# A change to a kernel

A Trainium2 kernel in raw Bass. Each change is traced through the code before it is run; then its result is given, and at the end why.

## The inputs

From the reference program:

~~~python
D_MODEL = 2048
BATCH = 1
SEQ = 256
DEPTH = 1
HEAD_DIM = 64
N_MIX_HEADS = D_MODEL // HEAD_DIM
A_HEADS = 3 * N_MIX_HEADS // 8
B_GROUPS = N_MIX_HEADS // 4
C_HEADS = N_MIX_HEADS - A_HEADS - B_GROUPS
A_WIDTH = A_HEADS * HEAD_DIM
B_WIDTH = B_GROUPS * HEAD_DIM
C_WIDTH = C_HEADS * HEAD_DIM
D_MIX = A_WIDTH + B_WIDTH + C_WIDTH
DILATED_PATTERNS = ((128, 1), (512, 4), (2048, 16))
BLOCK = 128
REL_BUCKETS = 32
REL_MAX_DISTANCE = 2048
CHUNK = 128
W_LORA = 64
A_LORA = 64
G_LORA = 256
C_LORA = W_LORA + A_LORA + G_LORA
C_IN_COLS = 3 * C_WIDTH + C_LORA
RWKV_GN_EPS = 64e-5
MEM_TOKENS = 256
MEM_HEADS = 4
MEM_HEAD_DIM = 128
MEM_INNER = MEM_HEADS * MEM_HEAD_DIM
D_FF = 5632
CONV_WIDTH = 3
IN_COLS = 3 * A_WIDTH + 2 * B_WIDTH + C_IN_COLS
NORM_EPS = 1e-6
NEG_INF = -1e30
DEPTH_2 = 2
HEAD_DIM_2 = 128
WINDOW = 128
RMS_EPS = 1e-6
NEG_INF_2 = -1e30
SWA_HEADS = 8
SWA_KV_HEADS = 2
SWA_WIDTH = SWA_HEADS * HEAD_DIM_2
SWA_KV_WIDTH = SWA_KV_HEADS * HEAD_DIM_2
def setup_inputs(seed=0):
    out = dict(first_inputs(seed))
    for name, value in second_inputs(seed + 1).items():
        if name != "x":
            out[name + "_2"] = value
    return out
def setup_inputs(seed=0):
    import zlib
    import numpy as np
    out = dict(_drawn_inputs(seed))
    spreads = {}
    factors = {'rwkv_a0': 3.366,
     'rwkv_k_k': 8.0,
     'rwkv_ln_bias': 8.0,
     'ffn_conv_b': 7.701,
     'norm_g_2': 8.0,
     'swa_sink_2': 8.0,
     'mla_q_norm_2': 8.0,
     'mla_w_uq_2': 3.237,
     'mla_kv_norm_2': 8.0,
     'diff_lambda_2': 2.766,
     'diff_subln_2': 8.0,
     'final_norm_2': 2.865}
    for name, (base, spread) in spreads.items():
        noise = np.random.default_rng([zlib.crc32(name.encode()), seed]).standard_normal(out[name].shape)
        drawn = base * np.exp(spread * noise) if base else spread * noise
        out[name] = jnp.asarray(drawn.astype(out[name].dtype))
    for name, factor in factors.items():
        out[name] = (out[name] * factor).astype(out[name].dtype)
    return out
~~~

## The kernel

This version passes the check below. Parts that the changes do not touch are left out, as marked.

~~~python
from contextlib import ExitStack
import math
import numpy as np
import concourse.bass as bass
from concourse import mybir
F32 = mybir.dt.float32
F32R = mybir.dt.float32r
I32 = mybir.dt.int32
ALU = mybir.AluOpType
ACT = mybir.ActivationFunctionType
AX = mybir.AxisListType
P = 128
S = 256
TB = S // P
D = 2048
# ... lines 16 to 23 left out
FB = D_FF // P
# ... lines 25 to 28 left out
LAYERS = 2
# ... lines 30 to 42 left out
class Steps:
    def __init__(self, chain, pe="", act="", dve="", pool=""):
# ... lines 45 to 47 left out
        for i, names in enumerate((pe, act, dve, pool)):
# ... lines 49 to 55 left out
class Stage:
    def __init__(self, count, name, src, groups, tok=None, ch=None, n_cols=512, units=4, kb=4,
                 wide=None):
        self.name, self.src, self.groups, self.tok, self.ch = name, src, groups, tok, ch
        self.n_cols, self.units, self.kb, self.n = n_cols, units, kb, kb * n_cols
        self.U, self.G = count["unit"], count["group"]
        count["unit"] += units * groups
# ... lines 63 to 69 stand in the diff
    def parity(self, g):
        return (self.G + g) % 2
    def wide_bank(self, g):
        return (self.wide + 4 * g) % 8
# ... lines 74 to 87 left out
def lanes_of(n_lanes, lengths):
    left, jobs, nxt = [0] * n_lanes, [[] for _ in range(n_lanes)], 0
# ... lines 90 to 98 left out
def hybrid_two_blocks(nc, I, out):
    with ExitStack() as ctx:
        def sb(name, shape, dt=F32):
            return ctx.enter_context(nc.sbuf_tensor(name, shape, dt))
        def new(name):
            return ctx.enter_context(nc.semaphore(name))
# ... lines 105 to 115 left out
        arena = sb("arena", [P, ARENA])
# ... lines 117 to 124 left out
        PS = ctx.enter_context(nc.psum_tensor("PS", [P, 8, 512], F32))
# ... lines 126 to 137 left out
        def ar(at, *dims):
            return view(arena, at, dims)
# ... lines 140 to 155 left out
        SQUARES = 4096
# ... lines 157 to 161 left out
        FF_JUNK, Y_FF = 14336, 16128
# ... lines 163 to 166 left out
        y, y_ff = ar(0, TB, D), ar(Y_FF, TB, D)
        squares = ar(SQUARES, TB, D)
# ... lines 169 to 173 left out
        ln_gain = cat[:, 1, 0:B_W]
        k_mem, q_mem, o_mem = ar(K_MEM, M_H, S), ar(Z_C, M_H, S), ar(Z_C + 1024, TB, M_I)
        v_mem = ar(V_MEM, TB, M_I)
        landed = [new(f"landed{j}") for j in range(4)]
# ... lines 178 to 185 stand in the diff
            new(n) for n in ("ident_in", "params_in", "exch_in", "rel_in", "rel_out", "rel_back", "x_in", "sgu_in", "masks_in",
                             "lora_in", "g_up_in", "ln_in", "gains_in", "pos_in", "small_in", "final_in", "out_done"))
        count = dict(unit=0, group=0, added=FB // 2)
        def w_cols(w, col0, stride=512, n_cols=512):
            v = w.rearrange("(k p) n -> p k n", p=P)
            return lambda g, j: v[:, 4 * j:4 * j + 4, bass.ds(g * stride + col0, n_cols)]
# ... lines 192 to 195 left out
        ST_MEM_K = Stage(count, "mem_k", w_cols(I["mem_wkv"][0], 0), 1, ch=(0, 512))
# ... lines 197 to 205 left out
        ST_OUT = Stage(count, "w_out", w_cols(I["w_out"][0], 0), 4, tok=(0, 512))
        ST_MEM_Q = Stage(count, "mem_q", w_cols(I["mem_wq"][0], 0), 1, ch=(0, 512))
        ST_MEM_O = Stage(count, "mem_o", lambda g, j: mem_o_rows[:, :, g * 512:(g + 1) * 512], 4, tok=(0, 512), units=1)
        ST_UP = Stage(count, "ffn_up", lambda g, j: tuple(w_up[:, 4 * j:4 * j + 4, bass.ds(g * S + a, S)]
                                                          for a in (0, D_FF)), FB // 2, ch=(0, 512), wide=0)
        ST_DOWN = Stage(count, "ffn_down", w_cols(I["ffn_w_down"][0], 0), 4, tok=(0, 512), units=FB // 4)
        ST2 = []
        for layer in range(LAYERS):
# ... lines 214 to 222 left out
        class Group:
# ... lines 224 to 232 left out
            def unit(self, k):
                return self.plus(2 * self.st.units, self.first + k)
            def slot_filled(self, j):
                return self.plus(8 * self.st.units, 16 * ((self.first + j) // 4 + 1))
            def number(self, k):
                return self.plus(2, self.st.G + self.c + k)
        def end_of(st):
            return Group(st, st.groups - 1)
        def load_units(sp, q, first=0, end=None):
            st = q.st
            for j in range(first, end or st.units):
                slot = (q.first + j) % 4
                if q.first + j >= 4:
                    sp.wait_ge(lo_made, q.unit(j - 3))
# ... lines 247 to 255 left out
        def split_hi(act, q, j):
# ... lines 257 to 260 left out
            if q.first + j >= 2:
                act.wait_ge(unit_used, q.unit(j - 1))
            act.activation(w_hi[:, slot % 2, :st.n], raw[:, slot, :st.n], ACT.Copy).then_inc(hi_made, 1)
        def split_lo(dve, q, j):
            st, slot = q.st, (q.first + j) % 4
            dve.wait_ge(hi_made, q.unit(j + 1))
            dve.tensor_tensor(w_lo[:, slot % 2, :st.n], raw[:, slot, :st.n], w_hi[:, slot % 2, :st.n].bitcast(F32),
                              ALU.subtract).then_inc(lo_made, 1)
        def evac_scalar(act, q):
            act.wait_ge(unit_used, q.unit(q.st.units))
            q.st.scalar_evac(act, q)
        def evac_vector(dve, q):
            dve.wait_ge(unit_used, q.unit(q.st.units))
            q.st.vector_evac(dve, q)
        def group_scalar(act, q, before=None, made=0):
# ... lines 276 to 284 left out
            if before is not None and before.st.scalar_end:
                before.st.scalar_end(act, before)
        def group_vector(dve, q, before=None, made=0, between=iter(())):
            st = q.st
            for j in range(st.units):
# ... lines 290 to 293 left out
                if j == min(1, st.units - 1) and before is not None:
                    evac_vector(dve, before)
                if j == 2 and before is not None and before.st.vector_mid:
                    before.st.vector_mid(dve, before)
                yield
# ... lines 299 to 310 stand in the diff
            if q.st.vector_end:
                q.st.vector_end(dve, q)
        def products_scalar(act, st, before=None, made=0, more=False, opening=None, ahead=None, ends=True):
            for g in range(st.groups):
                yield from opening if opening and g == 0 else group_scalar(act, Group(st, g), before, 0 if g else made)
                before = Group(st, g)
# ... lines 317 to 325 stand in the diff
                    next(scale, None)
                else:
                    yield from group_vector(dve, Group(st, g), before, 0 if g else made, scale)
                before = Group(st, g)
# ... lines 330 to 336 stand in the diff
            return pe.matmul(ps, l_lo, r_hi, start=False, stop=stop, skip_group_check=skip)
        def multiply(pe, q, j, row=None):
            st, bank, slot = q.st, (2 * q.parity, 2 * q.parity + 1), (q.first + j) % 2
            if j == 0 and st.G + q.c >= 2:
                late = 0 if st.wide == 0 and q.c == 0 and q.i is None else -1
                pe.wait_ge(act_evac, q.number(late))
                pe.wait_ge(dve_evac, q.number(late))
            pe.wait_ge(lo_made, q.unit(j + 1))
            wh = w_hi[:, slot, :st.n].rearrange("p (k n) -> p k n", k=st.kb)
            wl = w_lo[:, slot, :st.n].rearrange("p (k n) -> p k n", k=st.kb)
            end = st.units * st.kb - 1
            last = None
            if st.tok:
                c0, n = st.tok
                at_once = bool(st.ch)
                for t in range(TB):
                    for k in range(st.kb):
                        kk = j * st.kb + k
                        o = PS[:, bank[1], t * n:(t + 1) * n] if at_once else PS[:, bank[t], :n]
                        hi, lo = st.left(kk) if st.left else (h_hi[:, kk, :], h_lo[:, kk, :])
# ... lines 357 to 362 stand in the diff
                    if row and c == 1:
                        scale_row_tensor(pe, row, ROW_BANK)
                    if row and q.bank + c == ROW_BANK:
                        pe.wait_ge(row.dve, row["row"])
# ... lines 367 to 384 left out
            last.then_inc(unit_used, 1)
        def products_tensor(pe, st, opening=None, row=None):
# ... lines 387 to 394 left out
        def plain_evac(st, dst_a, dst_b):
            def scalar(act, q):
                d = dst_a(q.g)
                act.activation(d, PS[:, 2 * q.parity, :size(d)], ACT.Copy).then_inc(act_evac, 1)
            def vector(dve, q):
                d = dst_b(q.g)
                dve.tensor_copy(d, PS[:, 2 * q.parity + 1, :size(d)]).then_inc(dve_evac, 1)
            st.scalar_evac, st.vector_evac = scalar, vector
        def scaled_evac(st, dst_a, dst_b, scale):
            def scalar(act, q):
                d = dst_a(q.g)
                act.wait_ge(scale.pool, scale["rstd"])
                act.activation(d, PS[:, 2 * q.parity, :size(d)], ACT.Copy, scale=scale.rstd[:, 0:1]).then_inc(act_evac, 1)
            def vector(dve, q):
                d = dst_b(q.g)
                dve.wait_ge(scale.pool, scale["rstd"])
                dve.tensor_scalar(d, PS[:, 2 * q.parity + 1, :size(d)], scale.rstd[:, 1:2], None, ALU.mult)\
                   .then_inc(dve_evac, 1)
            st.scalar_evac, st.vector_evac = scalar, vector
        def scaled_to_channels(st, at, blk0, scale):
            def half(g, b):
                return blocks_in(arena[:, bass.ds(g * 1024 + (at + blk0 * S + 512 * b), 512)], 2)
            def scalar(act, q):
                act.activation(half(q.g, 0), blocks_in(PS[:, 2 * q.parity, :], 2), ACT.Copy).then_inc(act_evac, 1)
            def vector(dve, q):
# ... lines 420 to 422 left out
                dve.wait_ge(act_evac, q.number(1))
                dve.tensor_tensor(half(q.g, 0), half(q.g, 0), row, ALU.mult).then_inc(dve_evac, 1)
# ... lines 425 to 435 left out
        def scaled_wide_evac(st, dst, scale):
# ... lines 437 to 439 left out
            def scalar(act, q):
                act.activation(blocks_in(dst(q.g), n), wide_sums(q, 0, 0, n), ACT.Copy).then_inc(act_evac, 1)
            def vector(dve, q):
                d = blocks_in(dst(q.g), n)
                dve.wait_ge(act_evac, q.number(1))
                dve.tensor_tensor(d, d, wide_sums(q, 1, 0, n), ALU.add).then_inc(added, 1)
                dve.wait_ge(scale.dve, scale["row"])
                dve.wait_ge(added, st.added0 + q.c + 1)
                dve.tensor_tensor(d, d, scale.row.unsqueeze(1).to_broadcast([P, n, S]), ALU.mult).then_inc(dve_evac, 1)
            st.scalar_evac, st.vector_evac = scalar, vector
        def wide_evac(st, dst):
            n = st.ch[1] // P
            def scalar(act, q):
                act.activation(blocks_in(dst(q.g), n), wide_sums(q, 0, 0, n), ACT.Copy).then_inc(act_evac, 1)
            def vector(dve, q):
                d = blocks_in(dst(q.g), n)
                dve.wait_ge(act_evac, q.number(1))
                dve.tensor_tensor(d, d, wide_sums(q, 1, 0, n), ALU.add).then_inc(dve_evac, 1)
# ... lines 458 to 464 left out
        def bc_scalar(act, q):
            act.activation(ar(Z_C, 512), PS[:, 2 * q.parity, :], ACT.Copy).then_inc(act_evac, 1)
        def bc_vector(dve, q):
            dve.tensor_copy(z_b[:, :, 768:1024], PS[:, 2 * q.parity + 1, :].rearrange("p (t n) -> p t n", t=TB))\
               .then_inc(dve_evac, 1)
# ... lines 470 to 472 left out
        def vb_scalar(act, q):
            bank = PS[:, 2 * q.parity, :]
            act.activation(z_v[:, 0, 512:768], bank[:, 0:256], ACT.Copy)
            act.activation(z_b[:, 0, 0:256], bank[:, 256:512], ACT.Copy).then_inc(act_evac, 1)
        def vb_vector(dve, q):
            bank = PS[:, 2 * q.parity + 1, :]
            dve.tensor_copy(z_v[:, 1, 512:768], bank[:, 0:256])
            dve.tensor_copy(z_b[:, 1, 0:256], bank[:, 256:512]).then_inc(dve_evac, 1)
# ... lines 481 to 485 left out
        def sandwich(st, ssq4, sums0):
            def chunk(a, t, g):
                return a[:, t, bass.ds(g * 512, 512)]
            def ga(g):
                return gains[:, bass.ds(g * 512, 512)]
            def scalar(act, q):
                bank = PS[:, 2 * q.parity, :]
                act.activation(chunk(squares, 0, q.g), bank, ACT.Square, accum_out=ssq4[:, 0, bass.ds(q.g, 1)])
                act.activation(chunk(cat, 0, q.g), bank, ACT.Copy).then_inc(act_evac, 1)
            def vector(dve, q):
                bank = PS[:, 2 * q.parity + 1, :]
                dve.tensor_tensor(chunk(y, 1, q.g), bank, ga(q.g), ALU.mult)
                dve.tensor_copy(chunk(cat, 1, q.g), bank).then_inc(dve_evac, 1)
            def scalar_end(act, q):
                act.wait_ge(dve_evac, q.number(1))
                act.activation(chunk(squares, 1, q.g), chunk(cat, 1, q.g), ACT.Square,
                               accum_out=ssq4[:, 1, bass.ds(q.g, 1)]).then_inc(squared, 1)
# ... lines 503 to 510 stand in the diff
            def ga(g):
                return gains[:, bass.ds(g * 512, 512)]
            def scalar(act, q):
                bank = PS[:, 2 * q.parity, :]
                act.activation(chunk(0, q.g), bank, ACT.Copy)
                act.activation(ar(FF_JUNK, 512), bank, ACT.Square, accum_out=ssq4[:, 0, bass.ds(q.g, 1)])\
                   .then_inc(act_evac, 1)
            def vector(dve, q):
                dve.tensor_copy(chunk(1, q.g), PS[:, 2 * q.parity + 1, :]).then_inc(dve_evac, 1)
            def scalar_end(act, q):
                act.wait_ge(dve_evac, q.number(1))
                act.activation(ar(FF_JUNK + 512, 512), chunk(1, q.g), ACT.Square,
                               accum_out=ssq4[:, 1, bass.ds(q.g, 1)]).then_inc(squared, 1)
            def vector_end(dve, q):
                dve.wait_ge(act_evac, q.number(1))
# ... lines 526 to 532 stand in the diff
        sandwich_in_place(ST_DOWN, ssq4[2], 8)
        minus_half = col(1)
        bias_job = Steps(Chain(new, "bias"), pe="rows", dve="half one copied")
        norm_chain, turn_chain = Chain(new, "norm"), Chain(new, "turn")
        CHUNKS = (slice(0, 512), slice(512, 1024), slice(1024, 2048))
# ... lines 538 to 541 left out
        def add_job():
            j = Steps(norm_chain, dve="sum mean x00 x01 x10 x11", pool="rstd")
            j.rstd = col(2)
            return j
        def added_norm_job(add):
            j = Steps(norm_chain, act="sq a0 a1 a2", dve="sum mean b0 b1 b2", pool="rstd")
# ... lines 548 to 553 left out
        def sums_vector(dve, j):
            dve.tensor_reduce(j.rstd, j.ssq.rearrange("p (t g) -> p t g", t=TB), AX.X, ALU.add).then_inc(j.dve, 1)
            dve.wait_ge(j.dve, j["sum"])
# ... lines 557 to 560 left out
        def changed_scalar(act, j, src, scaled):
            if j.add:
                for t, h in HALVES:
                    act.wait_ge(j.add.dve, j.add[f"x{t}{h}"])
                    last = act.activation(half_row(scaled, t, h), half_row(src, t, h), ACT.Square,
                                          accum_out=j.ssq[:, 2 * t + h:2 * t + h + 1])
# ... lines 567 to 602 left out
        def quarters_vector(dve, j, y=y):
            for c in range(4):
                for t in range(TB):
                    last = dve.scalar_tensor_tensor(out=x[:, t, quarter(c)], in0=y[:, t, quarter(c)],
                                                    scalar=j.rstd[:, t:t + 1], in1=x[:, t, quarter(c)], op0=ALU.mult,
                                                    op1=ALU.add)
                last.then_inc(j.dve, 1)
                yield
        def squares_scalar(act, j):
            for c in range(4):
                act.wait_ge(j.add.dve, j.add[f"x{c}"])
                for t in range(TB):
                    last = act.activation(cat[:, t, quarter(c)], x[:, t, quarter(c)], ACT.Square,
                                          accum_out=j.ssq[:, 4 * t + c:4 * t + c + 1])
# ... lines 617 to 619 left out
        def mean_vector(dve, j, ssq):
            dve.tensor_reduce(j.rstd, ssq, AX.X, ALU.add).then_inc(j.dve, 1)
            dve.wait_ge(j.dve, j["sum"])
            dve.tensor_scalar(j.rstd, j.rstd, 1.0 / D, EPS, ALU.mult, ALU.add).then_inc(j.dve, 1)
# ... lines 624 to 644 left out
        def rows_scalar(act, j, src, scaled):
            act.activation(scaled[:, 0, :], src[:, 0, :], ACT.Square, accum_out=j.ssq[:, 0:1]).then_inc(j.act, 1)
# ... lines 647 to 652 left out
        def rows_vector(dve, j, src, scaled):
            dve.scalar_tensor_tensor(out=scaled[:, 1, :], in0=src[:, 1, :], scalar=1.0, in1=src[:, 1, :], op0=ALU.mult,
                                     op1=ALU.mult, accum_out=j.ssq[:, 1:2]).then_inc(j.dve, 1)
# ... lines 656 to 708 left out
        def opening_tensor(pe, st, j, block, ready=None):
# ... lines 710 to 718 left out
        def opening_scalar(act, st, j, gain=None, rows=iter(()), made=1):
# ... lines 720 to 731 left out
        def opening_vector(dve, st, j, gain=None, rows=iter(()), made=1):
# ... lines 733 to 744 left out
        def unscaled_opening_scalar(act, st, j, gain, squares=iter(()), made=1):
# ... lines 746 to 762 left out
        def unscaled_opening_vector(dve, st, j, gain, quarters=iter(()), made=1):
# ... lines 764 to 788 left out
        def add_vector(dve, j, ssq, y=y):
            dve.tensor_reduce(j.rstd, ssq, AX.X, ALU.add).then_inc(j.dve, 1)
            dve.wait_ge(j.dve, j["sum"])
# ... lines 792 to 834 left out
        def prepare_vector(dve):
            for n, k0 in enumerate(SHIFTS):
                diff, z = ar(CAT + (A_W + B_W) * (n % 2), 3, S), zc[:, k0:k0 + 3, :]
                if n == 0:
                    dve.wait_ge(act_evac, ST_VB.G)
                    dve.wait_ge(dve_evac, ST_VB.G)
# ... lines 841 to 862 left out
        def square_vector(dve, src1, junk1, ssq):
            return dve.scalar_tensor_tensor(out=junk1, in0=src1, scalar=1.0, in1=src1, op0=ALU.mult, op1=ALU.mult,
                                            accum_out=ssq[:, 1:2])
# ... lines 866 to 891 left out
        def gating_scalar(act):
# ... lines 893 to 898 left out
            act.wait_ge(act_evac, ST_B1.G1)
            act.wait_ge(dve_evac, ST_B1.G1)
# ... lines 901 to 1040 left out
        def recur_tensor(pe, j):
# ... lines 1042 to 1047 left out
            if j.first:
                pe.wait_ge(lora_in, 48)
                pe.wait_ge(prep.act, prep["vt2"])
                pe.wait_ge(act_evac, ST_V0.G1)
                pe.wait_ge(dve_evac, ST_V0.G1)
# ... lines 1053 to 1148 left out
        def recur_scalar(act, j):
# ... lines 1150 to 1158 left out
            act.activation(u0, kk, ACT.Square).then_inc(j.act, 1)
# ... lines 1160 to 1310 left out
        def finish_tensor(pe, j, made, bank, at=0):
# ... lines 1312 to 1325 left out
        def finish_scalar(act, j, made, sq):
# ... lines 1327 to 1329 left out
            act.activation(rows2(sq), yt_b, ACT.Square).then_inc(j.act, 1)
# ... lines 1331 to 1333 left out
        def finish_vector(dve, j, made, bank, mean, var, sq, vb_, at0=0, gates_made=None):
# ... lines 1335 to 1411 left out
        def dilated_tensor(pe, j):
# ... lines 1413 to 1416 left out
            if h < 2:
                pe.wait_ge(rel_back, 16)
                pe.wait_ge(act_evac, ST_V0.G1)
                pe.wait_ge(dve_evac, ST_V0.G1)
# ... lines 1421 to 1442 left out
        def dilated_scalar(act, j):
# ... lines 1444 to 1447 left out
            for t_, (o, n) in enumerate(DILATED):
                act.activation(p_[:, o:o + n], PS[:, bank, o:o + n], ACT.Exp, bias=nm[:, t_:t_ + 1], scale=0.125,
                               accum_out=den[:, t_:t_ + 1]).then_inc(j.act, 1)
# ... lines 1451 to 1481 left out
        def attention_norm_scalar(act, j):
# ... lines 1483 to 1485 left out
            act.activation(attention_junk(0), cat[:, 0, 0:A_W], ACT.Square, accum_out=j.ssq[:, 0:1]).then_inc(j.act, 1)
# ... lines 1487 to 1562 left out
        def heads(lanes, n, name, pairs, scale, v, put, put_steps, bias=None, sink=None, put_act=""):
# ... lines 1564 to 1617 left out
        def head_scalar(act, j):
# ... lines 1619 to 1622 left out
            act.wait_ge(j.dve, j["neg1"] if job["sink"] is not None else j["neg"])
            for t_ in range(TB):
                act.activation(p_[:, t_ * S:(t_ + 1) * S], src[:, t_ * S:(t_ + 1) * S], ACT.Exp, bias=nm[:, t_:t_ + 1],
                               scale=mem_pos[:, t_:t_ + 1] if job["name"] == "mem" else job["scale"],
                               accum_out=den[:, t_:t_ + 1]).then_inc(j.act, 1)
# ... lines 1628 to 1652 left out
                dve.tensor_scalar(nm, nm, job["scale"], job["sink"], ALU.mult, ALU.max).then_inc(j.dve, 1)
# ... lines 1654 to 1660 left out
                    dve.tensor_scalar(nm, nm, -job["scale"], None, ALU.mult).then_inc(j.dve, 1)
# ... lines 1662 to 1691 left out
        def mem_starts(pe):
            pe.wait_ge(act_evac, ST_MEM_Q.G1)
            pe.wait_ge(dve_evac, ST_MEM_Q.G1)
# ... lines 1695 to 1702 left out
        def up_scalar(act, q):
            if q.c >= 2:
                act.wait_ge(gated_made, q.plus(2, q.c - 1))
            act.activation(rows_up[:, q.parity, :, :], wide_sums(q, 0), ACT.Copy).then_inc(act_evac, 1)
        up_scale = []
        def up_vector(dve, q):
            scale, = up_scale
            dve.wait_ge(act_evac, q.number(1))
            up = rows_up[:, q.parity, :, :]
            dve.tensor_tensor(up, up, wide_sums(q, 1), ALU.add).then_inc(added, 1)
            dve.wait_ge(scale.dve, scale["row"])
            dve.wait_ge(added, q.plus(2, q.c + 1))
            dve.tensor_tensor(up, up, scale.row.unsqueeze(1).to_broadcast([P, 4, S]), ALU.mult).then_inc(dve_evac, 1)
        def conv_scalar(act, q):
            act.wait_ge(dve_evac, q.number(1))
# ... lines 1718 to 1721 left out
            last.then_inc(first_tap, 1)
        def conv_vector(dve, q):
            dve.wait_ge(first_tap, q.plus(2, q.c + 1))
            for back in (1, 2):
                if back == 2:
                    dve.wait_ge(taps, q.plus(4, 2 * q.c + 1))
# ... lines 1728 to 1733 left out
                last.then_inc(taps, 1)
        def gate_scalar(act, q):
            act.wait_ge(taps, q.plus(4, 2 * q.c + 2))
            act.activation(conv[:, q.parity, 0:2, :], conv[:, q.parity, 0:2, :], ACT.Gelu_apprx_tanh).then_inc(gelu_made, 1)
        def gate_vector(dve, q):
            dve.wait_ge(gelu_made, q.plus(2, q.c + 1))
            dve.tensor_tensor(act_ff[:, bass.ds(q.g * (2 * S), 2 * S)],
                              conv[:, q.parity, 0:2, :].rearrange("p c n -> p (c n)"),
                              conv[:, q.parity, 2:4, :].rearrange("p c n -> p (c n)"), ALU.mult).then_inc(gated_made, 1)
        ST_UP.scalar_evac, ST_UP.vector_evac = up_scalar, up_vector
        ST_UP.scalar_mid, ST_UP.vector_mid = conv_scalar, conv_vector
        ST_UP.scalar_end, ST_UP.vector_end = gate_scalar, gate_vector
# ... lines 1746 to 1788 left out
        ST_DOWN.left = down_left
        def down_first_tensor(pe):
            for j in range(ST_DOWN.units):
                pe.wait_ge(ff_lo, j + 1)
                multiply(pe, Group(ST_DOWN, 0), j)
                yield
        def down_first_scalar(act):
            before = end_of(ST_UP)
            for j in range(ST_DOWN.units):
                act.wait_ge(gated_made, 2 * j + 2)
                if j == FF_EARLY // 4:
                    act.wait_ge(unit_used, ST_UP.U1)
                act.activation(down_hi(j), gated_blocks(j), ACT.Copy).then_inc(ff_hi, 1)
# ... lines 1802 to 1809 left out
        def down_first_vector(dve):
            before = end_of(ST_UP)
            for j in range(ST_DOWN.units):
                dve.wait_ge(ff_hi, j + 1)
                dve.tensor_tensor(ff_lo_blocks[:, 4 * j:4 * j + 4, :], gated_blocks(j), down_hi(j).bitcast(F32),
                                  ALU.subtract).then_inc(ff_lo, 1)
# ... lines 1816 to 1909 left out
        def kv_evac(st, scale):
            def scalar(act, q):
                act.wait_ge(scale.pool, scale["rstd"])
                for t in range(TB):
                    last = act.activation(ztok[:, t, AV:AV + 256], PS[:, 2 * q.parity + 1, t * 256:(t + 1) * 256], ACT.Copy,
                                          scale=scale.rstd[:, t:t + 1])
                last.then_inc(act_evac, 1)
            def vector(dve, q):
                dve.wait_ge(scale.dve, scale["row"])
                dve.tensor_tensor(ar(ZT + 8 * S, 2, S), blocks_in(PS[:, 2 * q.parity, :], 2),
                                  scale.row.unsqueeze(1).to_broadcast([P, 2, S]), ALU.mult).then_inc(dve_evac, 1)
            st.scalar_evac, st.vector_evac = scalar, vector
        def out2_scalar(act, q):
            act.activation(y2[:, bass.ds(q.g * 512, 512)], PS[:, 2 * q.parity, :], ACT.Copy).then_inc(act_evac, 1)
        def out2_vector(dve, q):
            xs = x[:, 1, bass.ds(q.g * 512, 512)]
            dve.tensor_tensor(xs, xs, PS[:, 2 * q.parity + 1, :], ALU.add).then_inc(dve_evac, 1)
        def out2_vector_end(dve, q):
# ... lines 1928 to 1939 stand in the diff
                        act.wait_ge(gained, 12 + 4 * layer + q.c + 1)
                    last = act.activation(ar(X_JUNK + 512 * t, 512), x[:, t, bass.ds(q.g * 512, 512)], ACT.Square,
                                          accum_out=ssq[:, 4 * t + q.g:4 * t + q.g + 1])
                last.then_inc(x_squared, 1)
            return scalar_end
        rows_norm = []
# ... lines 1946 to 1951 stand in the diff
            scaled_to_tokens(st["tok"], ztok, AG, scale)
            scaled_evac(st["tok_end"], lambda g: ztok[:, 0, AG + 2048:AG + 2240],
                        lambda g: ztok[:, 1, AG + 2048:AG + 2240], scale)
            scaled_to_channels(st["c_qk"], ZT, 10, scale)
            scaled_to_tokens(st["c_vg"], ztok, CV, scale)
        gate_chain, rank_chain, diff_chain = Chain(new, "gates"), Chain(new, "ranks"), Chain(new, "subln")
# ... lines 1958 to 1962 left out
        for layer in range(LAYERS):
            L2.append(dict(
                gates=Steps(gate_chain, act="g0 g1 g2 exp", dve="m0 m1 sum lam subln"),
# ... lines 1966 to 1971 left out
        def gates_scalar(act, layer):
            g = L2[layer]["gates"]
            yield
            for n, (g0, wide) in enumerate(((AG, 512), (AG + 512, 512), (BG, 512))):
                if n == 0:
                    act.wait_ge(act_evac, ST2[layer]["tok_end"].G1)
                    act.wait_ge(dve_evac, ST2[layer]["tok_end"].G1)
# ... lines 1979 to 1983 left out
            act.wait_ge(g.dve, g["sum"])
# ... lines 1985 to 2040 left out
        def ranks_scalar(act, layer):
# ... lines 2042 to 2044 left out
            for (c0, nb, gname, dst), n in zip(RANKS, "qk"):
                wd = nb * P
                if n == "q":
                    act.wait_ge(act_evac, ST2[layer]["tok_end"].G1)
                    act.wait_ge(places.act, places["sin"])
                act.activation(ar(QR, wd), ztok[:, 0, c0:c0 + wd], ACT.Square,
                               accum_out=L2[layer][n + "ss"][:, 0:1]).then_inc(r.act, 1)
# ... lines 2052 to 2069 left out
        def ranks_vector(dve, layer):
            r = L2[layer]["ranks"]
            yield
            for (c0, nb, gname, dst), n in zip(RANKS, "qk"):
                wd, ss, rs = nb * P, L2[layer][n + "ss"], L2[layer][n + "rs"]
                if n == "q":
                    dve.wait_ge(dve_evac, ST2[layer]["tok_end"].G1)
                    dve.wait_ge(act_evac, ST2[layer]["tok_end"].G1)
# ... lines 2078 to 2137 left out
        def put_diff_scalar(act, j):
            h, second = j.job["h"] // 2, j.job["h"] % 2
            ssq = L2[j.job["layer"]]["ssq"]
            if second:
                for t_ in range(TB):
                    act.wait_ge(j.dve, j[f"put{t_}"])
                    act.activation(sd(P * (4 * t_ + h), P), diff_out[:, t_, h * P:(h + 1) * P], ACT.Square,
                                   accum_out=ssq[:, 4 * t_ + h:4 * t_ + h + 1]).then_inc(j.act, 1)
# ... lines 2146 to 2148 left out
        def second_heads(layer):
            def starts(pe):
                st, g, r = ST2[layer], L2[layer]["gates"], L2[layer]["ranks"]
                pe.wait_ge(act_evac, st["c_vg"].G1)
                pe.wait_ge(dve_evac, st["c_vg"].G1)
# ... lines 2154 to 2261 left out
        add_out = quarters_add_job()
        n_memq, t_memq = scale_job(add_out, dve="sum mean pos neg"), turn_job()
        t_o = turn_job(M_H, single=False)
        add_mem = quarters_add_job()
        n_ffn, t_ffn = scale_job(add_mem, FF_ROW, FF_TILE), turn_job()
        up_scale.append(n_ffn)
        add_ffn = quarters_add_job()
        n_l, t_l, t_mixed = [], [], []
        for layer in range(LAYERS):
# ... lines 2271 to 2304 left out
        def out_opening_scalar(act):
            ends = late_scalar(act)
# ... lines 2307 to 2326 left out
        def out_opening_vector(dve):
            ends = late_vector(dve)
# ... lines 2329 to 2350 left out
            split_lo(dve, Group(ST_OUT, 0), 3)
# ... lines 2352 to 2360 left out
        def outputs_ready(layer):
            def ready(pe, k):
                if k % 4 == 0:
                    pe.wait_ge(gained, 12 + 4 * (layer - 1) + k // 4 + 1)
# ... lines 2365 to 2373 stand in the diff
        def mem_scale_steps(dve):
            j = n_mem
            dve.scalar_tensor_tensor(out=cat[:, 1, :], in0=mem_rows[:, 1, :], scalar=1.0, in1=mem_rows[:, 1, :],
                                     op0=ALU.mult, op1=ALU.mult, accum_out=j.ssq[:, 1:2]).then_inc(j.dve, 1)
# ... lines 2378 to 2392 left out
        def layer_scale(dve, layer):
            if layer:
                dve.wait_ge(x_squared, 4 * layer)
# ... lines 2396 to 2465 left out
        def _(act):
# ... lines 2467 to 2474 left out
            run(products_scalar(act, ST_MEM_K, more=True,
                                opening=unscaled_opening_scalar(act, ST_MEM_K, t_mem, gain_of("g_src"), made=0)))
            act.activation(cat[:, 0, :], mem_rows[:, 0, :], ACT.Square, accum_out=n_mem.ssq[:, 0:1]).then_inc(mem_squared, 1)
# ... lines 2478 to 2486 left out
            act.dma_start(hankel, bass.AP(I["scratch"].tensor, 0, [[1, P], [384, A_H], [1, S]])).then_inc(rel_back, 16)
# ... lines 2488 to 2501 left out
            run(products_scalar(act, ST_OUT, opening=out_opening_scalar(act), ahead=ST_MEM_Q))
            run(products_scalar(act, ST_MEM_Q, opening=unscaled_opening_scalar(act, ST_MEM_Q, t_memq, gain_of("g_mem"),
# ... lines 2504 to 2506 left out
            split_hi(act, Group(ST_MEM_O, 0), 0)
            for n in range(2):
                turn_pair_scalar(act, t_o, n)
            run(products_scalar(act, ST_MEM_O, made=1, ahead=ST_UP))
            up_scalar_program(act, unscaled_opening_scalar(act, ST_UP, t_ffn, gain_of("g_ffn"), squares_scalar(act, n_ffn)))
            run(products_scalar(act, ST_DOWN, opening=down_first_scalar(act), ahead=ST2[0]["q"]))
            for layer in range(LAYERS):
                st = ST2[layer]
                squares = end_scalar(act, end_of(ST2[layer - 1]["out"])) if layer else squares_scalar(act, n_l[layer])
                if layer == 0:
                    act.wait_ge(add_ffn.dve, add_ffn["sum"])
                    act.dma_start(pos_i[:, 0:S], bcast("positions_2", 0, S)).then_inc(pos_in, 16)
                    for t_ in range(TB):
                        act.dma_start(pos_i[:, S + t_:S + t_ + 1], bass.AP(I["positions_2"].tensor, t_ * P, [[1, P], [1, 1]]))\
                           .then_inc(pos_in, 16)
                    act.dma_start(ar(INV, L2_HALF), bcast("inv_freq", 0, L2_HALF)).then_inc(pos_in, 16)
                opening = unscaled_opening_scalar(act, st["q"], t_l[layer], gain_of(f"g_l{layer}"), squares)
                fill = places_scalar(act) if layer == 0 else iter(())
                weave(products_scalar(act, st["q"], more=True, opening=opening), fill)
# ... lines 2526 to 2531 left out
                run(products_scalar(act, st["kv"], before=end_of(st["q"]), more=True))
                run(products_scalar(act, st["tok"], before=end_of(st["kv"]), more=True))
                run(products_scalar(act, st["tok_end"], before=end_of(st["tok"]), more=True))
# ... lines 2535 to 2538 left out
                act.wait_ge(act_evac, st["c_vg"].G1)
                act.wait_ge(dve_evac, st["c_vg"].G1)
# ... lines 2541 to 2545 left out
                run(products_scalar(act, st["out"], opening=opening_scalar(act, st["out"], t_mixed[layer]),
                                    ahead=next_q(layer), ends=layer == LAYERS - 1))
# ... lines 2548 to 2552 left out
        def _(dve):
# ... lines 2554 to 2557 left out
            run(products_vector(dve, ST_MEM_K, more=True,
                                opening=unscaled_opening_vector(dve, ST_MEM_K, t_mem, gain_of("g_src"), made=0),
# ... lines 2560 to 2564 left out
            run(products_vector(dve, ST_BC, more=True, opening=opening_vector(dve, ST_BC, t_x, gain_of("g_mix"))))
            run(products_vector(dve, ST_C, before=end_of(ST_BC), more=True))
            run(products_vector(dve, ST_CE, before=end_of(ST_C), more=True))
            run(products_vector(dve, ST_VB, before=end_of(ST_CE), more=True))
            fill = prepare_vector(dve)
            weave(products_vector(dve, ST_B1, before=end_of(ST_VB), more=True), fill)
            fill = together(fill, gating_vector(dve))
            weave(products_vector(dve, ST_QK, before=end_of(ST_B1), more=True), fill)
            weave(products_vector(dve, ST_V0, before=end_of(ST_QK)), fill)
            run(fill)
            dve.tensor_scalar(one_minus_ka, params[:, PARAM_AT["k_a"]:PARAM_AT["k_a"] + CB], -1.0, 1.0, ALU.mult,
                              ALU.add).then_inc(rk_start.dve, 1)
            mixer(dve, recur_vector, side_vector)
            run(products_vector(dve, ST_OUT,
# ... lines 2579 to 2586 stand in the diff
            run(products_vector(dve, ST_MEM_Q, more=True,
                                opening=unscaled_opening_vector(dve, ST_MEM_Q, t_memq, gain_of("g_mem"), quarters)))
            mem_scale_vector(dve)
            last_vector(dve, end_of(ST_MEM_Q))
            on_all_lanes(dve, lane_vector, mem_lanes)
            split_lo(dve, Group(ST_MEM_O, 0), 0)
            for n in range(2):
                turn_pair_vector(dve, t_o, n)
# ... lines 2595 to 2602 stand in the diff
            up_vector_program(dve, unscaled_opening_vector(dve, ST_UP, t_ffn, gain_of("g_ffn"), quarters),
                              scale_vector(dve, n_ffn))
# ... lines 2605 to 2616 stand in the diff
                fill = places_vector(dve) if layer == 0 else iter(())
                weave(products_vector(dve, st["q"], more=True, opening=opening, scale=layer_scale(dve, layer)), fill)
                run(fill)
                run(products_vector(dve, st["kv"], before=end_of(st["q"]), more=True))
                run(products_vector(dve, st["tok"], before=end_of(st["kv"]), more=True))
                run(products_vector(dve, st["tok_end"], before=end_of(st["tok"]), more=True))
                fill = together(gates_vector(dve, layer), ranks_vector(dve, layer))
                weave(products_vector(dve, st["c_qk"], before=end_of(st["tok_end"]), more=True), fill)
                weave(products_vector(dve, st["c_vg"], before=end_of(st["c_qk"])), fill)
# ... lines 2626 to 2628 left out
                for j in lanes_end(lanes2[layer]):
                    dve.wait_ge(j.act, j.act1)
                dve.tensor_scalar(ssq, ssq, 1.0 / P, EPS, ALU.mult, ALU.add).then_inc(d.dve, 1)
                lanes_made(dve, lanes2[layer])
# ... lines 2633 to 2639 stand in the diff
            dve.wait_ge(final.pool, final["rstd"])
            for t, h in HALVES:
                dve.scalar_tensor_tensor(out=half_row(cat, t, h), in0=half_row(x, t, h), scalar=final.rstd[:, t:t + 1],
                                         in1=final_gain[:, h * (D // 2):(h + 1) * (D // 2)], op0=ALU.mult, op1=ALU.mult)\
                   .then_inc(final.dve, 1)
        @block.gpsimd
        def _(pool):
# ... lines 2647 to 2650 left out
            pool.wait_ge(unit_used, ST_V0.U1)
# ... lines 2652 to 2679 left out
        def _(sp):
# ... lines 2681 to 2695 left out
            sp.wait_ge(unit_used, ST_V0.U1)
# ... lines 2697 to 2716 left out
            sp.wait_ge(add_out.dve, add_out["x3"])
# ... lines 2718 to 2720 left out
            sp.wait_ge(add_mem.dve, add_mem["x3"])
# ... lines 2722 to 2790 left out
~~~

## The check

Each version is built for the chip and then run in the instruction-level simulator with its race detector on. The run must end, and the outputs must be finite and agree with the reference within bounds. A version can fail by a data race, a semaphore race, a deadlock, NaN or inf, wrong values, a read of memory that it has not written, or a refusal by the build. The simulator fills memory that was never written with NaN and refuses most reads of bytes that still belong to an earlier tile.

## Change 1, to the kernel above

~~~diff
--- before.py
+++ after.py
@@ -63,7 +63,7 @@
         count["group"] += groups
         self.U1, self.G1 = count["unit"], count["group"]
         self.wide = wide
-        self.left = None
+        self.left = self.early = self.scalar_last = self.vector_last = None
         self.scalar_mid = self.vector_mid = self.scalar_end = self.vector_end = None
     def unit(self, g):
         return self.U + self.units * g
@@ -178,8 +178,8 @@
         right_landed = [new(f"right_landed{j}") for j in range(4)]
         hi_made, lo_made, unit_used, act_evac, dve_evac, squared, gained = (
             new(n) for n in ("hi_made", "lo_made", "unit_used", "act_evac", "dve_evac", "squared", "gained"))
-        x_squared, added, first_tap, taps, gelu_made, gated_made, ff_hi, ff_lo = (
-            new(n) for n in ("x_squared", "added", "first_tap", "taps", "gelu_made", "gated", "ff_hi", "ff_lo"))
+        first_rows, x_squared, added, first_tap, taps, gelu_made, gated_made, ff_hi, ff_lo = (
+            new(n) for n in ("first_rows", "x_squared", "added", "first_tap", "taps", "gelu_made", "gated", "ff_hi", "ff_lo"))
         mem_in = [new(f"mem_in{c}") for c in range(4)]
         (ident_in, params_in, exch_in, rel_in, rel_out, rel_back, x_in, sgu_in, masks_in, lora_in, g_up_in, ln_in, gains_in,
          pos_in, small_in, final_in, out_done) = (
@@ -299,12 +299,18 @@
             if before is not None and before.st.vector_end:
                 before.st.vector_end(dve, before)
         def last_scalar(act, q):
+            if q.st.scalar_last:
+                q.st.scalar_last(act, q)
+                return
             evac_scalar(act, q)
             if q.st.scalar_mid:
                 q.st.scalar_mid(act, q)
             if q.st.scalar_end:
                 q.st.scalar_end(act, q)
         def last_vector(dve, q):
+            if q.st.vector_last:
+                q.st.vector_last(dve, q)
+                return
             evac_vector(dve, q)
             if q.st.vector_mid:
                 q.st.vector_mid(dve, q)
@@ -317,9 +323,8 @@
             if ahead:
                 split_hi(act, Group(ahead, 0), 0)
             if not more:
-                (last_scalar if ends else evac_scalar)(act, before)
-        def products_vector(dve, st, before=None, made=0, more=False, opening=None, ahead=None, scale=iter(()),
-                            ends=True):
+                (last_scalar if ends else before.st.scalar_first)(act, before)
+        def products_vector(dve, st, before=None, made=0, more=False, opening=None, ahead=None, scale=iter(())):
             for g in range(st.groups):
                 if opening and g == 0:
                     yield from opening
@@ -330,7 +335,7 @@
             if ahead:
                 split_lo(dve, Group(ahead, 0), 0)
             if not more:
-                (last_vector if ends else evac_vector)(dve, before)
+                last_vector(dve, before)
         def three_pass(pe, ps, l_hi, l_lo, r_hi, r_lo, start, stop, skip=False):
             pe.matmul(ps, l_hi, r_hi, start=start, stop=False, skip_group_check=skip)
             pe.matmul(ps, l_hi, r_lo, start=False, stop=False, skip_group_check=skip)
@@ -357,6 +362,8 @@
                         last = three_pass(pe, o, hi[:, t * P:(t + 1) * P], lo[:, t * P:(t + 1) * P],
                                           wh[:, k, c0:c0 + n], wl[:, k, c0:c0 + n], kk == 0 and not (at_once and t),
                                           kk == end, at_once)
+                    if t == 0 and st.early is not None and q.c == st.groups - 1 and j == st.units - 1:
+                        last.then_inc(first_rows, 1)
             if st.wide is not None:
                 c0, n = st.ch
                 for c in range(n // P):
@@ -503,8 +510,20 @@
             def vector_end(dve, q):
                 dve.wait_ge(act_evac, q.number(1))
                 dve.tensor_tensor(chunk(y, 0, q.g), chunk(cat, 0, q.g), ga(q.g), ALU.mult).then_inc(gained, 1)
+            def scalar_last(act, q):
+                act.wait_ge(first_rows, st.early)
+                scalar(act, q)
+                act.wait_ge(unit_used, q.unit(q.st.units))
+                act.activation(chunk(squares, 1, q.g), PS[:, 2 * q.parity + 1, :], ACT.Square,
+                               accum_out=ssq4[:, 1, bass.ds(q.g, 1)]).then_inc(squared, 1)
+            def vector_last(dve, q):
+                vector_end(dve, q)
+            def vector_rest(dve):
+                q = end_of(st)
+                dve.tensor_tensor(chunk(y, 1, q.g), PS[:, 2 * q.parity + 1, :], ga(q.g), ALU.mult).then_inc(dve_evac, 1)
+                dve.wait_ge(dve_evac, q.number(1))
             st.scalar_evac, st.vector_evac, st.scalar_end, st.vector_end = scalar, vector, scalar_end, vector_end
-            st.sums1 = sums0 + 4
+            st.scalar_last, st.vector_last, st.vector_rest = scalar_last, vector_last, vector_rest
         def sandwich_in_place(st, ssq4, sums0):
             def chunk(t, g):
                 return y_ff[:, t, bass.ds(g * 512, 512)]
@@ -526,7 +545,24 @@
                 dve.tensor_tensor(chunk(0, q.g), chunk(0, q.g), ga(q.g), ALU.mult)
                 dve.wait_ge(squared, sums0 + q.c + 1)
                 dve.tensor_tensor(chunk(1, q.g), chunk(1, q.g), ga(q.g), ALU.mult).then_inc(gained, 1)
+            def scalar_last(act, q):
+                act.wait_ge(first_rows, st.early)
+                scalar(act, q)
+                act.wait_ge(unit_used, q.unit(q.st.units))
+                act.wait_ge(squared, sums0 + q.c)
+                act.activation(ar(FF_JUNK + 512, 512), PS[:, 2 * q.parity + 1, :], ACT.Square,
+                               accum_out=ssq4[:, 1, bass.ds(q.g, 1)]).then_inc(squared, 1)
+            def vector_last(dve, q):
+                dve.wait_ge(act_evac, q.number(1))
+                dve.tensor_tensor(chunk(0, q.g), chunk(0, q.g), ga(q.g), ALU.mult).then_inc(gained, 1)
+            def vector_rest(dve):
+                q = end_of(st)
+                dve.tensor_tensor(chunk(1, q.g), PS[:, 2 * q.parity + 1, :], ga(q.g), ALU.mult).then_inc(dve_evac, 1)
+                dve.wait_ge(dve_evac, q.number(1))
             st.scalar_evac, st.vector_evac, st.scalar_end, st.vector_end = scalar, vector, scalar_end, vector_end
+            st.scalar_last, st.vector_last, st.vector_rest = scalar_last, vector_last, vector_rest
+        for n, early in enumerate([ST_OUT, ST_MEM_O, ST_DOWN] + [s["out"] for s in ST2]):
+            early.early = n + 1
         ssq4 = [col(TB * 4).rearrange("p (t g) -> p t g", t=TB) for _ in range(3)]
         sandwich(ST_OUT, ssq4[0], 0)
         sandwich(ST_MEM_O, ssq4[1], 4)
@@ -1928,12 +1964,22 @@
             dve.wait_ge(act_evac, q.number(1))
             xs = x[:, 0, bass.ds(q.g * 512, 512)]
             dve.tensor_tensor(xs, xs, y2[:, bass.ds(q.g * 512, 512)], ALU.add).then_inc(gained, 1)
+        def out2_scalar_first(act, q):
+            act.wait_ge(first_rows, q.st.early)
+            out2_scalar(act, q)
+        def out2_vector_last(dve, q):
+            out2_vector_end(dve, q)
+            dve.wait_ge(unit_used, q.unit(q.st.units))
+            out2_vector(dve, q)
+        def out2_scalar_last(act, q):
+            out2_scalar_first(act, q)
+            q.st.scalar_end(act, q)
         def squares_of(layer):
             def scalar_end(act, q):
                 ssq = rows_norm[layer].ssq
                 if layer or q.c:
                     act.wait_ge(x_squared, 4 * layer + q.c)
-                for t in (1, 0):
+                for t in (0, 1) if q.c == q.st.groups - 1 else (1, 0):
                     if t:
                         act.wait_ge(dve_evac, q.number(1))
                     else:
@@ -1946,6 +1992,8 @@
         for layer, st in enumerate(ST2):
             st["out"].scalar_end = squares_of(layer)
             st["out"].scalar_evac, st["out"].vector_evac, st["out"].vector_end = out2_scalar, out2_vector, out2_vector_end
+            st["out"].scalar_last, st["out"].vector_last = out2_scalar_last, out2_vector_last
+            st["out"].scalar_first = out2_scalar_first
         def evacuations(st, scale):
             scaled_wide_evac(st["q"], lambda g: arena[:, bass.ds(g * 1024 + ZT, 1024)], scale)
             kv_evac(st["kv"], scale)
@@ -2365,9 +2413,6 @@
             return ready
         def end_scalar(act, q):
             q.st.scalar_end(act, q)
-            yield
-        def end_vector(dve, q):
-            q.st.vector_end(dve, q)
             yield
         def next_q(layer):
             return ST2[layer + 1]["q"] if layer + 1 < LAYERS else None
@@ -2579,8 +2624,9 @@
                                 opening=gains_then(dve, out_opening_vector(dve)),
                                 ahead=ST_MEM_Q))
             dve.wait_ge(squared, 4)
+            mean_vector(dve, add_out, ssq4[0])
+            ST_OUT.vector_rest(dve)
             dve.wait_ge(gained, 4)
-            mean_vector(dve, add_out, ssq4[0])
             dve.wait_ge(add_out.pool, add_out["rstd"])
             quarters = quarters_vector(dve, add_out)
             some(quarters, 2)
@@ -2595,8 +2641,9 @@
             dve.wait_ge(gains_in, 32)
             run(products_vector(dve, ST_MEM_O, made=1, ahead=ST_UP))
             dve.wait_ge(squared, 8)
+            mean_vector(dve, add_mem, ssq4[1])
+            ST_MEM_O.vector_rest(dve)
             dve.wait_ge(gained, 8)
-            mean_vector(dve, add_mem, ssq4[1])
             dve.wait_ge(add_mem.pool, add_mem["rstd"])
             quarters = quarters_vector(dve, add_mem)
             some(quarters, 2)
@@ -2605,12 +2652,13 @@
             dve.wait_ge(gains_in, 48)
             run(products_vector(dve, ST_DOWN, opening=down_first_vector(dve), ahead=ST2[0]["q"]))
             dve.wait_ge(squared, 12)
+            mean_vector(dve, add_ffn, ssq4[2])
+            ST_DOWN.vector_rest(dve)
             dve.wait_ge(gained, 12)
-            mean_vector(dve, add_ffn, ssq4[2])
             dve.wait_ge(add_ffn.pool, add_ffn["rstd"])
             for layer in range(LAYERS):
                 st, d = ST2[layer], L2[layer]["diff"]
-                quarters = end_vector(dve, end_of(ST2[layer - 1]["out"])) if layer else quarters_vector(dve, add_ffn, y_ff)
+                quarters = iter(()) if layer else quarters_vector(dve, add_ffn, y_ff)
                 if layer == 0:
                     some(quarters, 2)
                 opening = unscaled_opening_vector(dve, st["q"], t_l[layer], gain_of(f"g_l{layer}"), quarters)
@@ -2633,7 +2681,7 @@
                 split_lo(dve, Group(st["out"], 0), 0)
                 run(products_vector(dve, st["out"],
                                     opening=opening_vector(dve, st["out"], t_mixed[layer], rows=diff_rows(dve, layer)),
-                                    ahead=next_q(layer), ends=layer == LAYERS - 1))
+                                    ahead=next_q(layer)))
             dve.wait_ge(x_squared, 4 * LAYERS)
             sums_vector(dve, final)
             dve.wait_ge(final_in, 16)
~~~

### Trace

1. Hunks in order.
 - Stage: adds `early`, `scalar_last`, `vector_last`, all None.
 - Semaphores: adds `first_rows`.
 - `last_scalar`/`last_vector`: call a stage's own last function if it is set.
 - `products_scalar`: `ends=False` now calls `scalar_first`. `products_vector` loses `ends`.
 - `multiply`: the last t == 0 matmul of an early stage's last unit increments `first_rows`.
 - `sandwich` and `sandwich_in_place`: `scalar_last`, `vector_last`, `vector_rest`. They touch banks 2p and 2p+1, `squares`/FF_JUNK, `cat`, `y`, `y_ff`, `ssq4`, and `squared`, `gained`, `dve_evac`. `sums1` goes.
 - `early` numbered 1..5.
 - `out2_*`: row 0 first, row 1 after; `squares_of` takes t order (0, 1) in the last group.
 - `end_vector` removed; main program: `mean_vector` precedes `vector_rest` in three places; layer 1 gets `iter(())`; `ends` dropped.

2. `first_rows`. Is each value reached once and in order? The guard is `t == 0 and ... q.c == st.groups - 1 and j == st.units - 1`. For ST_OUT this is group 3, unit 3. For ST_MEM_O it is group 3, unit 0, since units=1. For ST_DOWN it is group 3, unit 10. The PE order OUT, MEM_O, DOWN, out0, out1 gives 1, 2, 3, 4, 5, matching `n + 1`. `last` at that point is the final t == 0 matmul, and the t == 1 pass rebinds it before `last.then_inc(unit_used, 1)`, so no instruction carries two increments. Only PE increments it. The Trainium skill's TensorE page has matmuls complete in program order, so bank 2p is finished when the value arrives.

3. Bank use in `scalar_last` of `sandwich`. ACT reads bank 2p while PE still writes 2p+1. These are different banks, which the Trainium skill's PSUM page allows. ACT then waits `unit_used` and squares bank 2p+1. Does DVE touch 2p+1 at that time? `vector_last` only runs `vector_end`: wait `act_evac`, then y row 0 from `cat`. The DVE read of 2p+1 is in `vector_rest`, behind `dve.wait_ge(squared, 4)`, which ACT's square of group 3 brings to 4 (3 before it). No collision.

4. Can PE overwrite 2p+1 while ACT squares it, now that `act_evac` is incremented before that square? Group 0 of a following non-wide stage has the other parity. `ST_MEM_Q`, the one such stage, has no group 1; the memory heads after it wait `dve_evac` up to `ST_MEM_Q.G1`, which includes the increment of the previous stage's last group. That increment belongs to `vector_rest`, which follows `squared`. ST_UP has `wide=0`, so `late` is 0 on its first group and the wait includes `vector_rest`. The `dve_evac` wait covers the ACT read too.

5. Statistics. `mean_vector` reads `ssq4`. Row 1's last entry is ordered by `squared`; row 0's by the `act_evac` wait in `vector_last`. The `gained` and `dve_evac` waits still precede `quarters_vector`, which reads y. With `sums0` 0, 4, 8 and four groups each, 4, 8, 12 are reached for both semaphores: `gained` once per group in `vector_last`, `squared` once in `scalar_last`. No one waits for a value that is gone.

6. FF_JUNK. ACT rewrites `ar(FF_JUNK + 512, 512)`, formerly ordered through `dve_evac`. The new line `act.wait_ge(squared, sums0 + q.c)` waits 11, the group 2 square. For the first half, `first_rows` carries the same PE waits as `unit_used` did, because the t == 1 pass has no wait before its last matmul. For `squares`, each group has its own 512 columns.

7. Does `gains` change under `vector_rest`? `gained` now reaches 4 before the last read of `gains`, which was not so before. The SP lines visible wait `add_out["x3"]` and `add_mem["x3"]`, which come from `quarters_vector`, behind `vector_rest`. The reload lines themselves are left out; the visible waits point to a safe order.

8. `out2`, last group. DVE: `vector_end` (wait `act_evac`, x row 0 += y2, `gained`), then wait `unit_used`, x row 1 += bank 2p+1, `dve_evac`. ACT: `first_rows`, copy 2p, then `scalar_end` with t=0 behind `gained` and t=1 behind `dve_evac`. `x_squared` rides on the t=1 square, the last one on ACT. DVE waits nothing of ACT after the copy, so there is no cycle. ACT reads bank 2p, DVE 2p+1.

9. Layer 1's opening. `outputs_ready` waits only `gained`: for k = 12 it is 12 + 0 + 3 + 1 = 16. Formerly row 1 was written before that increment; now row 1 of columns 1536 to 2047 is written after it. Can PE transpose old row 1? `opening_tensor` is left out, so its further waits are not visible. What bounds it: sixteen blocks of 256 tokens, at two per bank, share banks 4 to 7, so transposes cannot all go out before some bank is emptied. `unscaled_opening_vector` follows `out2_vector` in DVE's program, and `unscaled_opening_scalar` is given `end_scalar`, whose t=1 square waits `dve_evac`. If q is `wide=0`, as ST_UP is, `multiply` at j == 0 also waits `dve_evac` up to the stage's G. Any of these reached before block 12 orders the read. This stays the weakest place, but the printed lines do not show a race.

10. `iter(())` as `quarters`: the same value is the default parameter, so an exhausted generator is accepted by the opening. The layer 0 stage `out` with `ends=False` uses `scalar_first`, set for both layers; the other ACT callers have `ends` true. `end_vector` and `sums1` have no visible remaining use. One more semaphore fits if the kernel's are not all taken; the total cannot be formed.

11. Operands. ACT Square from fp32 PSUM to SBUF with an accumulator is what `scalar` already does. DVE `tensor_tensor` in `vector_rest` has one PSUM input and one SBUF input, within the limit of one PSUM tensor input. Values are the same, since the squared data was a plain copy of the same bank.

12. Weighing. The semaphore counts, banks and junk buffers close. The riskiest new access is PE's read of x row 1 in block 12 of layer 1's opening, where `gained` no longer covers it; the turn work that DVE and ACT do after `out2_vector`, with ACT's `act.wait_ge(dve_evac, q.number(1))`, is the likely order. The forecast is a pass, with a data race there as the main alternative.

Verdict before the run: it passes the check (chance of passing: 70 in 100).

### Result

The version failed with a data race.

~~~text
RaceCondition: Single-core race (core 0)
READ(arena) without proper synchronization with prior op WRITE(arena) that updates pos_in to 16, but this READ only waited on pos_in >= 0. The prior op is SDMA packets on HWDGE queue of Activation (qActDynamicHW) engines 0,1,2,3,4,5,6,7,8,9,10,11,12,13,14,15 (#9 on engine 0).
Prior Instruction I-12533 : ACT DMACopy wait:S[norm_dve]>=26 out=[dt.int32@arena_set+22056:[[22400, 128], [1, 256]]] in=[dt.int32@in_positions_2_set:[[0, 128], [1, 256]]] queue=qActDynamicHW mode=Copy oob_is_err=True cce_op=AluOpType.bypass single_packet=False ant_dge_precooked=True  update:S[pos_in]+=16
Current Instruction I-15232 : DVE TensorTensor out=[dt.float32@arena_set+19712:[[22400, 128], [1, 512]]] in=[dt.float32@PS_set+512:[[4096, 128], [1, 512]], dt.float32@arena_set+21888:[[22400, 128], [1, 512]]] op=AluOpType.mult  update:S[dve_evac]++1
~~~

## Trying a fix

The DVE multiply reads `arena` at 21888, 512 words, and writes 19712: `vector_rest` of `ST_DOWN`, last quarter of `gains`. Activation's `positions_2` DMA writes 22056 to 22311, inside that quarter, after waiting only `norm_dve` >= 26, `add_ffn["sum"]`. Change 1 moved `mean_vector(dve, add_ffn, ssq4[2])` before `ST_DOWN.vector_rest(dve)`, so "sum" now arrives before the read. A repair must hold the DMAs until that read's own increment, `dve_evac` at `ST_DOWN.G1`; waiting there keeps the early mean. The same slip stands in `outputs_ready`: `gained` at 16 now precedes `out2_vector`, which writes x row 1's last quarter. Block 12 needs the `dve_evac` of that stage; left-out lines likely order it already, but the explicit wait makes it certain.

~~~diff
--- before.py
+++ after.py
@@ -2411,4 +2411,6 @@
                 if k % 4 == 0:
                     pe.wait_ge(gained, 12 + 4 * (layer - 1) + k // 4 + 1)
+                if k == 12:
+                    pe.wait_ge(dve_evac, ST2[layer - 1]["out"].G1)
             return ready
         def end_scalar(act, q):
@@ -2560,5 +2562,5 @@
                 squares = end_scalar(act, end_of(ST2[layer - 1]["out"])) if layer else squares_scalar(act, n_l[layer])
                 if layer == 0:
-                    act.wait_ge(add_ffn.dve, add_ffn["sum"])
+                    act.wait_ge(dve_evac, ST_DOWN.G1)
                     act.dma_start(pos_i[:, 0:S], bcast("positions_2", 0, S)).then_inc(pos_in, 16)
                     for t_ in range(TB):
~~~

`dve_evac` reaches `ST_DOWN.G1` only with `vector_rest`, which follows "sum" and the `squared` wait in DVE's program, so the new wait covers all that the old one did. ACT has posted every square DVE needs by then, so no cycle forms. The PE wait asks for an increment that DVE makes before its opening. The remaining risk is another reuse of memory in left-out lines that relied on "sum" or `gained`. Chance of passing: 83 in 100.

The patched version passed the check.

The run confirms the first hunk: the overwrite now waits for the last read, which cures the fault and keeps the early mean, though not an early start of the position DMAs. The "must" above is too strict: a later increment that DVE makes after `vector_rest`, such as `add_ffn["x0"]`, would also order the DMAs after the read. The second hunk adds more order than the message asks for. It was not tested alone, and whether it is needed rests on the left-out `opening_tensor`. The patched version was not run on a chip.

## Why change 1 failed

A wait frees memory for a new write only if its increment is ordered after the last use of the old contents; the rule comes from the code and the message. Before the change `dve.wait_ge(gained, 12)` stood ahead of `mean_vector`, and `gained` rode on the last read of `gains`. A chip would be exposed too: the Trainium skill's overview calls unsynchronised access to the same memory a real hazard. Whether the DMA would arrive in time was not run.

The trace in hindsight. Step 7 went wrong. It noticed that a completion signal now precedes "the last read of `gains`", but tested only the SP waits on `x3` and let "the visible waits point to a safe order" close the question. It assumed that only SP reuses that memory. It also followed `gained` and never listed who waits for `"sum"`, the other signal moved. Step 5's "No one waits for a value that is gone" looked at values, not at what a value had guaranteed. A search for `add_ffn["sum"]` finds the ACT wait directly before DMAs into `pos_i`, which suggests that it releases memory. The position of `pos_i` is not printed in the kernel, but the weakened guard is.

Step 5 also misstates that `gained` comes "once per group in `vector_last`": groups 0 to 2 raise it in `vector_end`, only the last in `vector_last`. Step 9's suspicion about `x` row 1 in layer 1, named in step 12 as the main alternative, is not what the message reports. The patched version adds a wait there, so its pass does not tell whether the order was already present.

To carry over. When a change moves an instruction that increments a semaphore ahead of other work on its engine, list every wait on that semaphore on all engines and check whether any of them releases memory that the delayed work still reads or writes, or hands over data that the delayed work has yet to write.
